# Start-up rework: in-order scheduling of the opening, weight splits and input squares paced through the first projection blocks, and a shorter path to the first operands

A Trainium2 kernel in Tile, reviewed for correctness before it was run.

## The reference

~~~python
import jax, jax.numpy as jnp
from jax import lax
import numpy as np
D_MODEL = 2048
BATCH = 1
SEQ = 256
DEPTH = 1
DEC_BATCH = 8
DEC_SEQ = 4
PAST_LEN = 2048
PAGE_SIZE = 128
CONV_DIM = D_MODEL // 2
CONV_GROUPS = 8
CONV_WIDTH = 3
SG_DIM = D_MODEL // 2
SG_GROUPS = 8
SG_HEAD = SG_DIM // SG_GROUPS
CHUNK = 128
D_FF = -(-8 * D_MODEL // (3 * 256)) * 256
N_MOD = 6
EPS = 1e-6
IN_SPLITS = (CONV_DIM, CONV_DIM, CONV_DIM, SG_DIM, SG_DIM, D_MODEL, D_MODEL)
IN_COLS = sum(IN_SPLITS)
kernel_name = "hybrid_shortconv_gmlp_decoder_step"
def _rms(x, gain):
    xf = x.astype(jnp.float32)
    y = xf * lax.rsqrt(jnp.mean(xf * xf, axis=-1, keepdims=True) + EPS)
    return (y * gain.astype(jnp.float32)).astype(x.dtype)
def _layer(x, c, conv_prefix, chunk, g_mix, g_ffn, w_ada, b_ada, w_in, w_conv, g_v, w_sg, b_sg,
           w_pa, w_pb, w_out, w_ffn_in, w_ffn_out):
    n, s, _ = x.shape
    mod = (jax.nn.silu(c) @ w_ada + b_ada).reshape(n, N_MOD, 1, D_MODEL)
    sh_m, sc_m, gt_m, sh_f, sc_f, gt_f = [mod[:, i] for i in range(N_MOD)]
    h = _rms(x, g_mix) * (1 + sc_m) + sh_m
    proj = h @ w_in
    idx = np.cumsum(IN_SPLITS)[:-1].tolist()
    b_gate, c_gate, hc, u, v, ga, gb = jnp.split(proj, idx, axis=-1)
    z = c_gate * hc
    zfull = jnp.concatenate([conv_prefix.astype(z.dtype), z], axis=1)
    conv = sum(w_conv[k] * zfull[:, k:k + s] for k in range(CONV_WIDTH))
    ya = b_gate * conv
    u = jax.nn.gelu(u)
    v = _rms(jax.nn.gelu(v), g_v)
    vg = v.reshape(n, s // chunk, chunk, SG_GROUPS, SG_HEAD)
    w_causal = jnp.tril(w_sg[:, :chunk, :chunk])
    sp = jnp.einsum('gts,bnsgc->bntgc', w_causal, vg) + b_sg[:, :chunk].T[None, None, :, :, None]
    yb = u * sp.reshape(n, s, SG_DIM)
    merged = jax.nn.sigmoid(ga) * (ya @ w_pa) + jax.nn.sigmoid(gb) * (yb @ w_pb)
    x = x + gt_m * (merged @ w_out)
    h2 = _rms(x, g_ffn) * (1 + sc_f) + sh_f
    gate, up = jnp.split(h2 @ w_ffn_in, 2, axis=-1)
    x = x + gt_f * ((jax.nn.silu(gate) * up) @ w_ffn_out)
    conv_state = zfull[:, -(CONV_WIDTH - 1):]
    v_rows = vg[:, -1]
    return x, conv_state, v_rows
def setup_inputs(seed: int = 0) -> dict:
    key = jax.random.key(seed)
    ks = jax.random.split(key, 24)
    nrm = lambda k, shape, scale: jax.random.normal(k, shape, jnp.float32) * scale
    L = DEPTH
    return {
        "x_prompt": nrm(ks[0], (BATCH, SEQ, D_MODEL), 1.0),
        "x_sample": nrm(ks[1], (DEC_BATCH, DEC_SEQ, D_MODEL), 1.0),
        "state_conv": nrm(ks[2], (L, DEC_BATCH, CONV_WIDTH - 1, CONV_DIM), 1.0),
        "c_prompt": nrm(ks[3], (BATCH, D_MODEL), 1.0),
        "c_sample": nrm(ks[4], (DEC_BATCH, D_MODEL), 1.0),
        "g_mix": 1.0 + nrm(ks[5], (L, D_MODEL), 0.02),
        "g_ffn": 1.0 + nrm(ks[6], (L, D_MODEL), 0.02),
        "w_ada": nrm(ks[7], (L, D_MODEL, N_MOD * D_MODEL), 0.5 * D_MODEL ** -0.5),
        "b_ada": nrm(ks[8], (L, N_MOD * D_MODEL), 0.02),
        "w_in": nrm(ks[9], (L, D_MODEL, IN_COLS), D_MODEL ** -0.5),
        "w_conv": nrm(ks[10], (L, CONV_WIDTH, CONV_DIM), CONV_WIDTH ** -0.5),
        "g_v": 1.0 + nrm(ks[11], (L, SG_DIM), 0.02),
        "w_sg": nrm(ks[12], (L, SG_GROUPS, CHUNK, CHUNK), CHUNK ** -0.5),
        "b_sg": 1.0 + nrm(ks[13], (L, SG_GROUPS, CHUNK), 0.02),
        "w_pa": nrm(ks[14], (L, CONV_DIM, D_MODEL), CONV_DIM ** -0.5),
        "w_pb": nrm(ks[15], (L, SG_DIM, D_MODEL), SG_DIM ** -0.5),
        "w_out": nrm(ks[16], (L, D_MODEL, D_MODEL), D_MODEL ** -0.5),
        "w_ffn_in": nrm(ks[17], (L, D_MODEL, 2 * D_FF), D_MODEL ** -0.5),
        "w_ffn_out": nrm(ks[18], (L, D_FF, D_MODEL), D_FF ** -0.5),
        "g_final": 1.0 + nrm(ks[19], (D_MODEL,), 0.02),
    }
def reference(x_prompt, x_sample, state_conv, c_prompt, c_sample, g_mix, g_ffn, w_ada, b_ada,
              w_in, w_conv, g_v, w_sg, b_sg, w_pa, w_pb, w_out, w_ffn_in, w_ffn_out, g_final):
    xp, xs = x_prompt, x_sample
    conv_p, conv_s, sgv_p, sgv_s = [], [], [], []
    for l in range(DEPTH):
        params = (g_mix[l], g_ffn[l], w_ada[l], b_ada[l], w_in[l], w_conv[l], g_v[l], w_sg[l],
                  b_sg[l], w_pa[l], w_pb[l], w_out[l], w_ffn_in[l], w_ffn_out[l])
        zero_prefix = jnp.zeros((xp.shape[0], CONV_WIDTH - 1, CONV_DIM), xp.dtype)
        xp, cp, vp = _layer(xp, c_prompt, zero_prefix, CHUNK, *params)
        xs, cs, vs = _layer(xs, c_sample, state_conv[l], xs.shape[1], *params)
        conv_p.append(cp); conv_s.append(cs); sgv_p.append(vp); sgv_s.append(vs)
    y_prompt = _rms(xp, g_final)
    y_sample = _rms(xs, g_final)
    return (y_prompt, y_sample, jnp.stack(conv_p), jnp.stack(conv_s), jnp.stack(sgv_p), jnp.stack(sgv_s))
_drawn_inputs = setup_inputs
def setup_inputs(seed=0):
    import zlib
    import numpy as np
    out = dict(_drawn_inputs(seed))
    spreads = {}
    factors = {'g_ffn': 8.0, 'g_v': 7.889, 'b_sg': 24.519, 'g_final': 8.369}
    for name, (base, spread) in spreads.items():
        noise = np.random.default_rng([zlib.crc32(name.encode()), seed]).standard_normal(out[name].shape)
        drawn = base * np.exp(spread * noise) if base else spread * noise
        out[name] = __import__('jax').numpy.asarray(drawn.astype(out[name].dtype))
    for name, factor in factors.items():
        out[name] = (out[name] * factor).astype(out[name].dtype)
    return out
~~~

## The kernel before

This version passed the check below.

~~~python
import numpy as np
import concourse.bass as bass
from concourse import mybir
F32 = mybir.dt.float32
F32R = mybir.dt.float32r
BF16 = mybir.dt.bfloat16
ALU = mybir.AluOpType
AF = mybir.ActivationFunctionType
P = 128
D = 2048
T = 288
TP = 256
TU = T + 10
NB = 8
NS = 4
NC = 9
DFF = 5632
SLOTS = 92
RAW = 7
SEG = 4
SPB = 4
GK = 0.7978845608028654
GC = 0.044715
EPS = 1e-6
C_BADA, C_GMIX, C_SEL, C_SELK, C_ID, C1_END = np.cumsum([0, 96, 16, 36, 18, 128]).tolist()
C_GFFN, C_GFIN, C_WCONV, C_STATE, C_MASK, C_MASKS, C2_END = np.cumsum([0, 16, 16, 24, 128, 128, 32]).tolist()
ADA_UNITS = [
    ("aA", (16, 16, 0, 0), 2, 4),
    ("aC", (18, 18, 2, 2), 3, 2),
    ("aD", (21, 21, 5, 5), 3, 2),
    ("aE", (24, 28, 8, 12), 4, 1),
    ("a2", (32, 36, 40, 44), 4, 1),
    ("a3", (48, 52, 56, 60), 4, 1),
    ("a4", (64, 68, 72, 76), 4, 1),
    ("a5", (80, 84, 88, 92), 4, 1),
]
TB = (0, 128, 160)
ROOTLESS = 32
LATER = 48
XCUT = (0, 2, 6, 10, 14, 16)
STREAMS = {
    "wA": (0, 2, 8),
    "wB": (2, 3, 4),
    "wX": (5, 3, 4),
    "wC": (2, 6, 2),
    "wD": (8, 8, 2),
    "pa": (0, 8, 2),
    "pb": (0, 8, 2),
    "wo": (0, 16, 1),
    "fk": (0, 4, 4),
    "fi": (0, 16, 1),
    "f0": (0, 11, 1),
    "f1": (11, 11, 1),
    "f2": (22, 11, 1),
    "f3": (33, 11, 1),
}
def decoder_kernel(tc, d):
    nc = tc.nc
    from contextlib import ExitStack
    with ExitStack() as es:
        def pool(name, bufs=1, **kw):
            return es.enter_context(tc.tile_pool(name=name, bufs=bufs, **kw))
        pc = pool("const")
        pw = pool("wstream")
        pslot = pool("slots", SLOTS)
        ptmp = pool("tmp", 5)
        pps = pool("psum", 4, space=bass.MemoryType.PSUM)
        with tc.manual_schedule(engines={nc.tensor.engine}):
            _body(tc, nc, d, pc, pw, pslot, ptmp, pps)
def _body(tc, nc, d, pc, pw, pslot, ptmp, pps):
    ids = [0]
    def nm(s):
        ids[0] += 1
        return f"{s}_{ids[0]}"
    def const(name, shape, dt=F32):
        return pc.tile(shape, dt, tag=name, name=name)
    def slot(dt=F32, shape=(P, T)):
        return pslot.tile(list(shape), dt, tag="s", name=nm("s"), padded_shape=[P, TU])
    def tmp(n=T):
        return ptmp.tile([P, n], F32, tag="t", name=nm("t"), padded_shape=[P, TU])
    def psmain():
        return pps.tile([P, 512], F32, tag="main", name=nm("pm"), bufs=4)
    def psmisc():
        return pps.tile([P, 512], F32, tag="misc", name=nm("px"), bufs=3)
    V, A, G, PE, SY = nc.vector, nc.scalar, nc.gpsimd, nc.tensor, nc.sync
    ct = const("ct", [P, 16, NC])
    A.dma_start(ct, d["c"])
    cp1 = const("cp1", [P, C1_END])
    A.dma_start(cp1, d["cpack1"])
    cp = const("cp", [P, C2_END])
    bada = cp1[:, C_BADA : C_BADA + 96]
    gmix = cp1[:, C_GMIX : C_GMIX + 16]
    gffn = cp[:, C_GFFN : C_GFFN + 16]
    gfin = cp[:, C_GFIN : C_GFIN + 16]
    wconv = cp[:, C_WCONV : C_WCONV + 24].rearrange("p (m k) -> p m k", k=3)
    state = cp[:, C_STATE : C_STATE + 128].rearrange("p (m b k) -> p m b k", m=8, k=2)
    ident = cp1[:, C_ID : C_ID + 128]
    mask = cp[:, C_MASK : C_MASK + 128]
    masks = cp[:, C_MASKS : C_MASKS + 32]
    sel = cp1[:, C_SEL : C_SEL + 36]
    selk = cp1[:, C_SELK : C_SELK + 18]
    x = const("x", [P, 16, T])
    def load_x(i):
        a, b = XCUT[i : i + 2]
        SY.dma_start(x[:, a:b, :], d["x"][:, a:b, :])
    ones = const("ones", [P, P])
    V.memset(ones, 1.0)
    mhalf = const("mhalf", [P, 16])
    V.memset(mhalf, -0.5)
    cs = const("cs", [P, 16, 32])
    V.memset(cs, 0.0)
    ctt = const("ctt", [P, 16, NC])
    A.activation(ctt, ct, AF.Tanh, scale=0.5)
    V.scalar_tensor_tensor(ctt, ctt, 1.0, ct, ALU.add, ALU.mult)
    V.tensor_scalar(cs[:, :, :NC], ctt, 0.5, None, ALU.mult)
    mod = const("mod", [P, 96, NC])
    gm1 = const("gm1", [P, 16, NC])
    gm2 = const("gm2", [P, 16, NC])
    zout = const("zout", [P, 8, 18])
    class SquareSum:
        def __init__(self):
            self.acc, self.last = None, None
        def add(self, a):
            q = tmp() if self.last is not None else ptmp.tile([P, T], F32, tag="acc", name=nm("acc"), bufs=1)
            A.activation(q, a, AF.Square)
            if self.last is not None:
                if self.acc is None:
                    self.acc = self.last
                else:
                    V.tensor_tensor(self.acc, self.acc, self.last, ALU.add)
            self.last = q
    def token_rstd(ss, n, half=False, gaps=None):
        got = {}
        steps = [lambda: sums(got, ss, 0), lambda: sums(got, ss, 3), lambda: roots(got, n, half)]
        for f, gap in zip(steps, gaps or (0, 0, 0)):
            if gaps:
                later(f, gap)
            else:
                f()
        return got
    def sums(got, ss, c):
        if c == 0:
            got["ps"] = psmisc()
        square_sum(got["ps"], ss.last if c else ss.acc, c, True, True)
    def square_sum(ps, a, c, first, last):
        for tb, o in enumerate(TB):
            PE.matmul(
                ps[:, c + tb : c + tb + 1],
                a[:, o : o + 128],
                ones[:, 0:1],
                start=first,
                stop=last,
                skip_group_check=True,
            )
    def roots(got, n, half, both=True):
        ps = got["ps"]
        r = got["r"] = ptmp.tile([P, 3], F32, tag="r", name=nm("r"), bufs=2)
        e = ptmp.tile([P, 3], F32, tag="e", name=nm("e"), bufs=2)
        V.tensor_scalar(e, ps[:, 0:3], 1.0 / n, EPS, ALU.mult, ALU.add)
        if both:
            V.scalar_tensor_tensor(e, ps[:, 3:6], 1.0 / n, e, ALU.mult, ALU.add)
        G.tensor_tensor(r, e, mhalf[:, 0:3], ALU.pow)
        if half:
            V.tensor_scalar(r, r, 0.5, None, ALU.mult)
    def rstd_bcast(got):
        r = got["r"]
        ps = psmisc()
        for tb in range(3):
            a = 0 if tb < 2 else 96
            PE.matmul(
                ps[:, TB[tb] + a : TB[tb] + 128],
                r[a:, tb : tb + 1].to_broadcast([P - a, P]),
                ident[a:, a:],
                start=True,
                stop=True,
            )
        return ps[:, :T]
    def triple(out, w, a, first, last):
        (wh, wl), (ah, al) = w, a
        PE.matmul(out, wh, ah, start=first, stop=False)
        PE.matmul(out, wh, al, start=False, stop=False)
        lh = PE.matmul(out, wl, ah, start=False, stop=last)
        since[0] += 1
        return lh
    pending, since = [], [0]
    def later(f, gap=0):
        if not pending:
            since[0] = 0
        pending.append((f, gap))
    def drain(force=False):
        while pending and (force or since[0] >= pending[0][1]):
            since[0] = 0
            pending.pop(0)[0]()
    def sam(ap):
        return ap.rearrange("p (b s) -> p b s", s=NS)
    def bc4(ap):
        return ap.unsqueeze(2).to_broadcast([P, NB, NS])
    def split(a, n=T):
        hi = slot(F32R, (P, n))
        A.copy(hi, a)
        lo = slot(F32R, (P, n))
        V.tensor_tensor(lo, a, hi.bitcast(F32), ALU.subtract)
        return hi, lo
    def normed(kt, rb):
        t = slot()
        V.tensor_tensor(t, x[:, kt, :], rb, ALU.mult)
        return t
    def modulate(ks, get, gm, sh0, out):
        hs, his = {}, {}
        def affine(k, t):
            h = tmp()
            hi = slot(F32R)
            A.activation(
                h[:, :TP], t[:, :TP], AF.Identity, bias=mod[:, sh0 + k, 0:1], scale=gm[:, k, 0:1]
            )
            V.tensor_tensor(sam(h[:, TP:]), sam(t[:, TP:]), bc4(gm[:, k, 1:]), ALU.mult)
            V.tensor_tensor(sam(h[:, TP:]), sam(h[:, TP:]), bc4(mod[:, sh0 + k, 1:]), ALU.add)
            A.copy(hi, h)
            hs[k], his[k] = h, hi
        def finish_(k):
            lo = slot(F32R)
            V.tensor_tensor(lo, hs[k], his[k].bitcast(F32), ALU.subtract)
            out[k] = (his[k], lo)
        ts = {}
        n = len(ks)
        for i in range(n + 2):
            if i < n:
                ts[i] = get(ks[i])
            if 1 <= i <= n:
                affine(ks[i - 1], ts.pop(i - 1))
            if i >= 2:
                finish_(ks[i - 2])
    def residual(m, ps, gt0):
        t = tmp()
        V.tensor_tensor(sam(t[:, TP:]), sam(ps[:, TP:T]), bc4(mod[:, gt0 + m, 1:]), ALU.mult)
        V.scalar_tensor_tensor(x[:, m, :TP], ps[:, :TP], mod[:, gt0 + m, 0:1], x[:, m, :TP], ALU.mult, ALU.add)
        V.tensor_tensor(x[:, m, TP:], t[:, TP:], x[:, m, TP:], ALU.add)
    def gelu2(a):
        q = tmp()
        A.activation(q, a, AF.Square)
        V.tensor_scalar(q, q, GC, 1.0, ALU.mult, ALU.add)
        V.tensor_tensor(q, q, a, ALU.mult)
        A.activation(q, q, AF.Tanh, scale=GK)
        V.scalar_tensor_tensor(a, q, 1.0, a, ALU.add, ALU.mult)
    class Step:
        defer = False
        raw = None
        parts = None
    class Ada(Step):
        cur = {}
        def __init__(self, unit, blk):
            self.name, self.fb, self.nq, self.nk = unit
            self.blk = blk
        def load(self):
            self.ks = 2 if self.fb[0] == self.fb[1] else 1
            n = self.nk * 512 * self.nq // self.ks
            self.raw = pw.tile([P, n], F32, tag="raw", name=nm("raw"), bufs=RAW, padded_shape=[P, 2048])
            w = 1024 if self.name == "aA" else n
            for o in range(0, n, w):
                SY.dma_start(self.raw[:, o : o + w], d[self.name][self.blk][:, o : o + w])
        def split(self):
            pass
        half = None
        def run(self):
            w, ks = self.nq * 128, self.ks
            if self.blk == 0:
                Ada.cur[self.name] = pps.tile([P, 512], F32, tag="ada", name=nm("ada"), bufs=1)
            acc = Ada.cur[self.name]
            for k in range(self.nk // ks):
                if self.half and 2 * k * ks == self.nk:
                    self.half()
                for j in range(4):
                    kt = self.blk * self.nk + k * ks + j % ks
                    o = (k * 4 + j) * w
                    PE.matmul(
                        acc[32 * j : 32 * j + 32, :w],
                        cs[:, kt, :],
                        self.raw[:, o : o + w],
                        start=(kt < ks),
                        stop=(kt >= 16 - ks),
                        tile_position=(0, 32 * j),
                        skip_group_check=True,
                    )
            if (self.blk + 1) * self.nk == 16 and not self.defer:
                self.tail()
        def tail(self, gap=3):
            w, ks, acc = self.nq * 128, self.ks, Ada.cur[self.name]
            ev = ptmp.tile([P, 512], F32, tag="ev", name=nm("ev"), bufs=1)
            A.copy(ev[:, :w], acc[:, :w])
            def rest():
                ps = psmisc()
                sl, ng = (sel, 4) if ks == 1 else (selk, 2)
                c = ng * NC
                for q in range(self.nq):
                    PE.matmul(ps[:, c * q : c * q + c], ev[:, 128 * q : 128 * q + 128], sl, start=True, stop=True)
                pv = ps[:, : c * self.nq].rearrange("p (q j i) -> p q j i", j=ng, i=NC)
                for j in range(ng):
                    f, nq = self.fb[j * ks], self.nq
                    V.tensor_tensor(
                        mod[:, f : f + nq, :],
                        pv[:, :, j, :],
                        bada[:, f : f + nq].unsqueeze(2).to_broadcast([P, nq, NC]),
                        ALU.add,
                    )
            if gap:
                later(rest, gap)
            else:
                rest()
    class Blk(Step):
        def __init__(self, name, idx, rhs, sink):
            self.name, self.idx, self.rhs, self.sink = name, idx, rhs, sink
            self.k0, self.nk, self.nm = STREAMS[name]
        def load(self):
            n = self.nk * self.nm * 128
            self.raw = pw.tile([P, n], F32, tag="raw", name=nm("raw"), bufs=RAW, padded_shape=[P, 2048])
            for a in range(0, n, self.cut or n):
                e = min(n, a + (self.cut or n))
                SY.dma_start(self.raw[:, a:e], d[self.name][self.idx][:, a:e])
        cut, width, outer = None, T, False
        def split(self, most=99):
            n = self.nk * self.nm
            nseg = -(-n // SEG)
            per = -(-n // nseg)
            self.parts = self.parts or []
            for s in range(len(self.parts), n, per):
                if most == 0:
                    return
                most -= 1
                e = min(n, s + per)
                w = (e - s) * 128
                hi = pw.tile([P, w], F32R, tag="hi", name=nm("hi"), bufs=SPB, padded_shape=[P, SEG * 128])
                A.copy(hi, self.raw[:, s * 128 : e * 128])
                lo = pw.tile([P, w], F32R, tag="lo", name=nm("lo"), bufs=SPB, padded_shape=[P, SEG * 128])
                V.tensor_tensor(lo, self.raw[:, s * 128 : e * 128], hi.bitcast(F32), ALU.subtract)
                for i in range(e - s):
                    self.parts.append((hi[:, i * 128 : i * 128 + 128], lo[:, i * 128 : i * 128 + 128]))
        def run(self):
            if self.outer:
                return self.run_outer()
            for j in range(self.nm):
                ps = psmain()
                for k in range(self.nk):
                    triple(
                        ps[:, : self.width], self.parts[j * self.nk + k], self.rhs(self.k0 + k), k == 0, k == self.nk - 1
                    )
                    if k < self.nk - 1:
                        drain()
                self.sink(self.idx * self.nm + j, ps)
                drain()
        def run_outer(self):
            pss = [psmain() for _ in range(self.nm)]
            h = self.nk // 2
            for k0 in (0, h):
                for j, ps in enumerate(pss):
                    for k in range(k0, k0 + h):
                        triple(ps[:, :T], self.parts[j * self.nk + k], self.rhs(self.k0 + k), k == 0, k == self.nk - 1)
            for j, ps in enumerate(pss):
                self.sink(self.idx * self.nm + j, ps)
            drain()
    class KBlk(Blk):
        def run(self):
            if self.idx == 0:
                S["kps"] = [psmain() if j else psmisc() for j in range(self.nm)]
            nb = 16 // self.nk
            for k in range(self.nk):
                ah, al = self.rhs(self.idx * self.nk + k)
                first, last = self.idx + k == 0, self.idx == nb - 1 and k == self.nk - 1
                for j in range(self.nm):
                    ps = S["kps"][j]
                    self.last = triple(ps[:, :TU], self.parts[k * self.nm + j], (ah, al), first, last)
                    if not last:
                        drain()
            if self.idx == nb - 1:
                drain(True)
                for j, ps in enumerate(S.pop("kps")):
                    self.sink(j, ps)
    class Do(Step):
        def __init__(self, f, gap=0):
            self.f, self.gap = f, gap
        def load(self):
            pass
        split = load
        def run(self):
            self.f()
    units = {u[0]: u for u in ADA_UNITS}
    def ada(name):
        u = units[name]
        return [Ada(u, b) for b in range(16 // u[3])]
    S = {}
    wb = const("wb", [P, 288], BF16)
    G.memset(wb, 1.0)
    idle = psmain()
    def warm(n):
        for _ in range(n):
            PE.matmul(idle[:, :T], wb[:, :P], wb, start=True, stop=True)
    def squares1():
        qs = []
        for i in range(4):
            q = pw.tile([P, 2048], F32, tag="raw", name=nm("q"), bufs=RAW)
            qs.append(q)
        def part_of(q, o, n):
            return q[:, o * T : (o + n) * T].rearrange("p (k t) -> p k t", t=T)
        q0, q4 = part_of(qs[3], 2, 2), part_of(qs[3], 0, 2)
        q1, q2, q3 = (part_of(q, 0, 4) for q in qs[:3])
        for i, q in enumerate((q0, q1, q2, q3, q4)):
            a, b = XCUT[i : i + 2]
            A.activation(q, x[:, a:b, :], AF.Square)
        V.tensor_tensor(q1[:, 0:2], q1[:, 0:2], q0, ALU.add)
        V.tensor_tensor(q1, q1, q2, ALU.add)
        V.tensor_tensor(q1, q1, q3, ALU.add)
        S["sq"] = [q1[:, i] for i in range(4)] + [q4[:, i] for i in range(2)]
    def sums1():
        got = S["r1"] = {"ps": psmisc()}
        qs = S.pop("sq")
        for i, q in enumerate(qs):
            for tb, o in enumerate(TB):
                PE.matmul(
                    got["ps"][:, tb : tb + 1],
                    q[:, o : o + 128],
                    ones[:, 0:1],
                    start=i + tb == 0,
                    stop=False,
                    skip_group_check=True,
                )
        roots(got, D, False, False)
    def norm1():
        ps = rstd_bcast(S["r1"])
        S["rb1"] = ptmp.tile([P, T], F32, tag="rb", name=nm("rb"), bufs=1)
        A.copy(S["rb1"], ps)
        mk_h1(0, 2, False).run()
    h1, xe = {}, {}
    def mk_xe():
        gm_of(0, 2)
        for k in range(2):
            a = tmp(TU)
            hi = slot(F32R, (P, TU))
            V.memset(a[:, T + NC :], 0.0)
            A.activation(a[:, :TP], x[:, k, :TP], AF.Copy, scale=gm1[:, k, 0:1])
            V.tensor_tensor(sam(a[:, TP:T]), sam(x[:, k, TP:]), bc4(gm1[:, k, 1:]), ALU.mult)
            V.tensor_copy(a[:, T : T + NC], mod[:, k, :])
            A.copy(hi, a)
            lo = slot(F32R, (P, TU))
            V.tensor_tensor(lo, a, hi.bitcast(F32), ALU.subtract)
            xe[k] = (hi, lo)
    def gm_of(k0, k1):
        V.scalar_tensor_tensor(
            gm1[:, k0:k1, :],
            mod[:, 16 + k0 : 16 + k1, :],
            1.0,
            gmix[:, k0:k1].unsqueeze(2).to_broadcast([P, k1 - k0, NC]),
            ALU.add,
            ALU.mult,
        )
    def mk_h1(k0, k1, gm=True):
        def f():
            if gm:
                gm_of(k0, k1)
            modulate(range(k0, k1), lambda k: normed(k, S["rb1"]), gm1, 0, h1)
        return Do(f)
    part, raws = {}, {}
    def sinkA(m, ps):
        t = slot(shape=(P, TU) if m < ROOTLESS else (P, T))
        part[m] = t[:, :T]
        w = T
        if m < ROOTLESS:
            raws[m], w = t, TU
        if m % 2:
            A.copy(t[:, :w], ps[:, :w])
        else:
            V.tensor_copy(t[:, :w], ps[:, :w])
    def rescale(m0, m1):
        def f():
            for m in range(m0, m1):
                t = raws.pop(m)
                G.tensor_tensor(t[:, :T], t[:, :T], S["rb1"], ALU.mult)
                A.activation(t[:, :TP], t[:, :TP], AF.Identity, bias=t[:, T : T + 1])
                V.tensor_tensor(sam(t[:, TP:T]), sam(t[:, TP:T]), bc4(t[:, T + 1 : T + NC]), ALU.add)
        return Do(f, None)
    def sinkB(m, ps):
        V.tensor_tensor(part[m], ps[:, :T], part[m], ALU.add)
    ya, yb, u2 = {}, {}, {}
    vn, wsg = {}, {}
    def sinkD(m, ps):
        a = part[m]
        V.tensor_tensor(a, ps[:, :T], a, ALU.add)
        if 32 <= m < 40:
            gelu2(a)
            if m == 32:
                S["accv"] = SquareSum()
            S["accv"].add(a)
        elif 24 <= m < 32:
            gelu2(a)
            u2[m - 24] = a
        elif m >= 40:
            A.activation(a, a, AF.Tanh, scale=0.5)
        elif m >= 16:
            mix_conv(m - 16)
    def mix_conv(j):
        b, c, hc = part.pop(j), part.pop(8 + j), part.pop(16 + j)
        z = tmp()
        V.tensor_tensor(z, c, hc, ALU.mult)
        V.tensor_copy(zout[:, j, 0:2], z[:, TP - 2 : TP])
        V.tensor_copy(zout[:, j, 2:].rearrange("p (b k) -> p b k", k=2), sam(z[:, TP:])[:, :, 2:])
        zs = ptmp.tile([P, NB, 6], F32, tag="zs", name=nm("zs"), bufs=2)
        V.tensor_copy(zs[:, :, 0:2], state[:, j])
        V.tensor_copy(zs[:, :, 2:], sam(z[:, TP:]))
        o = tmp()
        w = [wconv[:, j, k : k + 1] for k in range(3)]
        V.tensor_scalar(o[:, :TP], z[:, :TP], w[2], None, ALU.mult)
        V.scalar_tensor_tensor(o[:, 1:TP], z[:, : TP - 1], w[1], o[:, 1:TP], ALU.mult, ALU.add)
        V.scalar_tensor_tensor(o[:, 2:TP], z[:, : TP - 2], w[0], o[:, 2:TP], ALU.mult, ALU.add)
        os = sam(o[:, TP:])
        V.tensor_scalar(os, zs[:, :, 2:], w[2], None, ALU.mult)
        V.scalar_tensor_tensor(os, zs[:, :, 1:5], w[1], os, ALU.mult, ALU.add)
        V.scalar_tensor_tensor(os, zs[:, :, 0:4], w[0], os, ALU.mult, ALU.add)
        V.tensor_tensor(o, o, b, ALU.mult)
        ya[j] = split(o)
        if j == 7:
            SY.dma_start(d["o_z"], zout)
    def v_stats():
        S["rv"] = token_rstd(S["accv"], 4096, True, (1, 1, 0))
        S["gv"] = []
        for i in range(4):
            t = slot(shape=(P, 256))
            SY.dma_start(t, d["gv"][:, 256 * i : 256 * i + 256])
            S["gv"].append(t)
    def v_transpose():
        def one(i, tb):
            def f():
                rv = S["rv"]["r"]
                o = 96 if tb == 2 else 0
                ps = psmisc()
                for q in range(2):
                    a = part[32 + 2 * i + q]
                    PE.transpose(ps[:, 128 * q : 128 * q + 128], a[:, TB[tb] : TB[tb] + 128], ident)
                t = slot(shape=(P, 256))
                V.scalar_tensor_tensor(
                    t[o:], ps[o:, :256], rv[o:, tb : tb + 1], S["gv"][i][o:], ALU.mult, ALU.mult
                )
                vn[tb, i] = t
                if tb == 1:
                    SY.dma_start(d["o_vp"][:, 256 * i : 256 * i + 256], t)
                if tb == 2:
                    SY.dma_start(d["o_vs"][:, 256 * i : 256 * i + 256], t[96:])
                    for q in range(2):
                        part.pop(32 + 2 * i + q)
            return f
        for i in range(4):
            for tb in range(3):
                later(one(i, tb), 2)
    def sg_load():
        for i in range(4):
            t = slot(shape=(P, 256))
            SY.dma_start(t, d["wsg"][:, 256 * i : 256 * i + 256])
            tv = t.rearrange("p (g t) -> p g t", g=2)
            G.tensor_tensor(tv, tv, mask.unsqueeze(1).to_broadcast([P, 2, P]), ALU.mult)
            b = slot(shape=(P, 256))
            SY.dma_start(b, d["bsg"][:, 256 * i : 256 * i + 256])
            wsg[i] = (tv, b.rearrange("p (g t) -> p g t", g=2))
        t = slot(shape=(P, 256))[96:]
        SY.dma_start(t, d["wsgs"])
        tv = t.rearrange("p (g t) -> p g t", g=8)
        G.tensor_tensor(tv, tv, masks[96:].unsqueeze(1).to_broadcast([32, 8, 32]), ALU.mult)
        wsg["s"] = tv
    def spatial(g):
        def f():
            i, q = g // 2, g % 2
            sl = slice(128 * q, 128 * q + 128)
            w, b = wsg[i]
            ps = psmisc()
            PE.matmul(ps[:, 0:128], vn[0, i][:, sl], w[:, q, :], start=True, stop=True)
            PE.matmul(ps[:, 128:256], vn[1, i][:, sl], w[:, q, :], start=True, stop=True)
            PE.matmul(ps[:, 256:288], vn[2, i][96:, sl], wsg["s"][:, g, :], start=True, stop=True)
            t = tmp()
            V.tensor_tensor(
                t[:, :TP].rearrange("p (n t) -> p n t", n=2),
                ps[:, :TP].rearrange("p (n t) -> p n t", n=2),
                b[:, q, :].unsqueeze(1).to_broadcast([P, 2, P]),
                ALU.add,
            )
            V.tensor_tensor(
                sam(t[:, TP:]), sam(ps[:, TP:T]), b[:, q, :NS].unsqueeze(1).to_broadcast([P, NB, NS]), ALU.add
            )
            V.scalar_tensor_tensor(t, t, 0.5, u2[g], ALU.mult, ALU.mult)
            yb[g] = split(t)
            part.pop(24 + g)
            if q:
                wsg.pop(i)
                for tb in range(3):
                    vn.pop((tb, i))
        return Do(f)
    m1, mg = {}, {}
    def sink_pa(m, ps):
        a = part.pop(40 + m)
        V.scalar_tensor_tensor(a, a, 1.0, ps[:, :T], ALU.add, ALU.mult)
        m1[m] = a
    def sink_pb(m, ps):
        b = part.pop(56 + m)
        V.scalar_tensor_tensor(b, b, 1.0, ps[:, :T], ALU.add, ALU.mult)
        a = m1.pop(m)
        V.tensor_tensor(a, a, b, ALU.add)
        mg[m] = split(a)
    def half_gt():
        V.tensor_scalar(mod[:, 32:48, :], mod[:, 32:48, :], 0.5, None, ALU.mult)
    def sink_wo(m, ps):
        residual(m, ps, 32)
        if m == 0:
            S["acc2"] = SquareSum()
        S["acc2"].add(x[:, m, :])
        if m == 8:
            V.scalar_tensor_tensor(
                gm2, mod[:, 64:80, :], 1.0, gffn.unsqueeze(2).to_broadcast([P, 16, NC]), ALU.add, ALU.mult
            )
        for k in range(2 * m - 16, 2 * m - 14) if m >= 8 else ():
            a = tmp(TU)
            A.activation(a[:, :TP], x[:, k, :TP], AF.Copy, scale=gm2[:, k, 0:1])
            G.tensor_tensor(sam(a[:, TP:T]), sam(x[:, k, TP:]), bc4(gm2[:, k, 1:]), ALU.mult)
            G.tensor_copy(a[:, T : T + NC], mod[:, 48 + k, :])
            G.memset(a[:, T + NC :], 0.0)
            xg[k] = split(a, TU)
    h2, xg = {}, {}
    def rstd2():
        S["r2"] = token_rstd(S["acc2"], D, gaps=(6, 3, 0))
    def norm2():
        ps = rstd_bcast(S["r2"])
        S["rb2"] = ptmp.tile([P, T], F32, tag="rb", name=nm("rb"), bufs=1)
        A.copy(S["rb2"], ps)
    def mk_h2(k0, k1):
        def f():
            modulate(range(k0, k1), lambda k: normed(k, S["rb2"]), gm2, 48, h2)
        return Do(f)
    act = {}
    def sink_fi(i, ps):
        f, up = i // 2, i % 2
        if not up:
            S["gate"] = ps
            return
        pg = S.pop("gate")
        t = tmp()
        A.activation(t, pg[:, :T], AF.Tanh, scale=0.5)
        V.scalar_tensor_tensor(t, t, 1.0, pg[:, :T], ALU.add, ALU.mult)
        V.scalar_tensor_tensor(t, t, 0.5, ps[:, :T], ALU.mult, ALU.mult)
        act[f] = split(t)
    def sink_fk(i, ps):
        w = ptmp.tile([P, NC], F32, tag="w9", name=nm("w9"), bufs=2)
        A.copy(w, ps[:, T : T + NC])
        t = slot()
        V.tensor_tensor(t, ps[:, :T], S["rb2"], ALU.mult)
        V.tensor_scalar(t[:, :TP], t[:, :TP], w[:, 0:1], None, ALU.add)
        V.tensor_tensor(sam(t[:, TP:]), sam(t[:, TP:]), bc4(w[:, 1:]), ALU.add)
        sink_fi(i, t)
    def sink_fo(q):
        def f(m, ps):
            residual(m, ps, 80)
            if q == 3:
                if m == 0:
                    S["acc3"] = SquareSum()
                S["acc3"].add(x[:, m, :])
                A.activation(x[:, m, :], x[:, m, :], AF.Copy, scale=gfin[:, m : m + 1])
        return f
    def finish():
        rb = rstd_bcast(token_rstd(S["acc3"], D))
        cuts = (0, 1, 2, 4, 6, 8, 10, 12, 14, 16)
        for i, j in zip(cuts, cuts[1:]):
            v = x[:, i:j, :]
            V.tensor_tensor(v, v, rb.unsqueeze(1).to_broadcast([P, j - i, T]), ALU.mult)
            SY.dma_start(d["o_y"][:, i:j, :], v)
    rh1 = h1.__getitem__
    def at(main, plan):
        out, n = [], 0
        for s in main:
            out.append(s)
            if isinstance(s, Blk):
                n += 1
                out += plan.pop(n, [])
        assert not plan
        return out
    aA, aC, aD, aE = ada("aA"), ada("aC"), ada("aD"), ada("aE")
    aA[3].defer = True
    wA = [Blk("wA", i, (xe if i < ROOTLESS // 8 else h1).__getitem__, sinkA) for i in range(9)]
    wB = [Blk("wB", i, rh1, lambda m, ps: sinkB(LATER + m, ps)) for i in range((72 - LATER) // 4)]
    wX = [Blk("wX", i, rh1, lambda m, ps: sinkB(LATER + m, ps)) for i in range((72 - LATER) // 4)]
    wC = [Blk("wC", i, rh1, sinkB) for i in range(LATER // 2)]
    for b in wA[: ROOTLESS // 8]:
        b.width = TU
    wA[0].cut, wA[1].cut, wA[2].cut = 512, 1024, 1024
    steps = [Do(lambda: warm(36)), aA[0], Do(lambda: warm(10)), aA[1], Do(lambda: warm(14)), aA[2], Do(lambda: warm(16)), aA[3]]
    steps += [Do(lambda: warm(2)), Do(lambda: aA[3].tail(0)), Do(mk_xe), Do(lambda: warm(12))]
    def root():
        later(sums1, 8)
        later(norm1, 6)
    plan = {2: [Do(root, None)], 6: aC[:4], 8: aC[4:] + [mk_h1(2, 5)]}
    for i in range(4):
        plan[5 + i] = [rescale(8 * i, 8 * i + 8)] + plan.get(5 + i, [])
    steps += at(wA, plan)
    steps += at(wB, {2: aD[:4], 4: aD[4:] + [mk_h1(5, 8)]})
    steps += at(wX + wC, {3: aE[:4], 8: aE[4:8], 13: aE[8:12], 18: aE[12:] + [mk_h1(8, 12), mk_h1(12, 16)]})
    def wD(m0, m1):
        return [Blk("wD", i, rh1, sinkD) for i in range(m0 // 2, m1 // 2)]
    first = wD(32, 40)
    first[0].outer = True
    steps2 = first + wD(24, 26) + [Do(v_stats)] + wD(26, 32)
    for j in range(0, 8, 2):
        steps2 += wD(j, j + 2) + wD(8 + j, 10 + j) + wD(16 + j, 18 + j)
    steps2 += wD(40, 44) + [Do(v_transpose)] + wD(44, 72) + [Do(sg_load)]
    sp = {2 + i // 2 + i % 2 * 0: [] for i in range(8)}
    for g in range(8):
        sp[2 + g // 2].append(spatial(g))
    steps2 += at([Blk("pa", i, ya.__getitem__, sink_pa) for i in range(8)], sp)
    steps2 += [Blk("pb", i, yb.__getitem__, sink_pb) for i in range(8)]
    steps2 += [Blk("wo", i, mg.__getitem__, sink_wo) for i in range(16)]
    a2, a3, a4, a5 = ada("a2"), ada("a3"), ada("a4"), ada("a5")
    visits = [a2[:4], a2[4:8], a2[8:12], a2[12:] + [Do(half_gt)]]
    visits += [a3[:4], a3[4:8], a3[8:12], a3[12:], a4[:4], a4[4:8], a4[8:12], a4[12:]]
    steps += at(steps2, dict(zip((2, 7, 12, 17, 22, 26, 30, 34, 39, 44, 49, 54), visits)))
    steps.append(Do(rstd2))
    def ffin(q):
        fi = [Blk("fi", i - 4, h2.__getitem__, lambda j, ps: sink_fi(j + 4, ps)) for i in range(max(4, 22 * q), 22 * q + 22)]
        return fi
    def ffout(q):
        return [Blk(f"f{q}", i, act.__getitem__, sink_fo(q)) for i in range(16)]
    fk = [KBlk("fk", i, xg.__getitem__, sink_fk) for i in range(4)]
    nxt = ffin(1)
    steps += [fk[0], Do(norm2, 6), mk_h2(0, 6), fk[1], mk_h2(6, 11), fk[2], mk_h2(11, 16), fk[3]]
    steps += at(ffin(0) + nxt[:2], {2: a5[:4], 6: a5[4:8], 10: a5[8:12], 14: a5[12:]})
    for q in range(3):
        steps += ffout(q) + nxt[2:]
        nxt = ffin(q + 2) if q < 2 else []
        steps += nxt[:2]
    steps += ffout(3) + [Do(finish, None)]
    AHEAD = RAW
    n = len(steps)
    stream = [s for s in steps if not isinstance(s, Do)]
    pos = {id(s): i for i, s in enumerate(stream)}
    for s in stream[:4]:
        s.load()
    load_x(0)
    for s in stream[4:6]:
        s.load()
    load_x(1)
    load_x(2)
    stream[6].load()
    load_x(3)
    load_x(4)
    squares1()
    SY.dma_start(cp, d["cpack2"])
    blks = [s for s in stream if isinstance(s, Blk)]
    nxt, cur = 0, 0
    for s in steps:
        if isinstance(s, Do):
            if pending and s.gap is not None:
                later(s.run, s.gap)
            else:
                s.run()
            continue
        i = pos[id(s)]
        if i + AHEAD < len(stream):
            stream[i + AHEAD].load()
        while (
            nxt < len(blks)
            and blks[nxt].raw is not None
            and nxt <= cur + 1
            and not (blks[nxt].defer and blks[nxt] is not s)
        ):
            blks[nxt].split()
            nxt += 1
        s.run()
        if isinstance(s, Blk):
            cur += 1
def _pack(w, k0, nk, nmt):
    c = w.shape[1]
    b = w[k0 * P : (k0 + nk) * P].reshape(nk, P, c // (nmt * P), nmt, P)
    return np.ascontiguousarray(b.transpose(2, 1, 3, 0, 4)).reshape(c // (nmt * P), P, nmt * nk * P)
def _feat(v):
    return np.ascontiguousarray(v.reshape(-1, P).T)
def kernel(**inputs):
    import concourse.bacc as _bacc
    import concourse.tile as _tile
    from concourse.bass_utils import run_bass_kernel_spmd as _run
    a = {k: np.asarray(v) for k, v in inputs.items()}
    arr = {}
    xall = np.concatenate([a["x_prompt"][0], a["x_sample"].reshape(NB * NS, D)], 0)
    arr["x"] = np.ascontiguousarray(xall.reshape(T, 16, P).transpose(2, 1, 0))
    call = np.concatenate([a["c_prompt"], a["c_sample"]], 0)
    arr["c"] = np.ascontiguousarray(call.reshape(NC, 16, P).transpose(2, 1, 0))
    wsg = a["w_sg"][0]
    tt = np.arange(P)
    mask = (tt[:, None] <= tt[None, :]).astype(np.float32)
    r = np.arange(32)
    masks = np.zeros((P, 32), np.float32)
    masks[96:] = (r[:, None] // NS == r[None, :] // NS) & (r[:, None] <= r[None, :])
    sel = np.zeros((P, 36), np.float32)
    selk = np.zeros((P, 18), np.float32)
    for j in range(4):
        for i in range(NC):
            sel[32 * j + i, NC * j + i] = 1
            selk[32 * j + i, NC * (j // 2) + i] = 1
    arr["cpack1"] = np.ascontiguousarray(np.concatenate([_feat(a["b_ada"][0]), _feat(a["g_mix"][0]), sel, selk, np.eye(P, dtype=np.float32)], 1))
    arr["cpack2"] = np.ascontiguousarray(
        np.concatenate(
            [
                _feat(a["g_ffn"][0]),
                _feat(a["g_final"]),
                a["w_conv"][0].reshape(3, 8, P).transpose(2, 1, 0).reshape(P, 24),
                a["state_conv"][0].reshape(NB, 2, 8, P).transpose(3, 2, 0, 1).reshape(P, 128),
                mask,
                masks,
            ],
            1,
        )
    )
    arr["gv"] = np.ascontiguousarray(np.broadcast_to(a["g_v"][0][None], (P, 1024)))
    arr["bsg"] = np.ascontiguousarray(np.broadcast_to(a["b_sg"][0].reshape(1, 1024), (P, 1024)))
    arr["wsg"] = np.ascontiguousarray(wsg.transpose(2, 0, 1)).reshape(P, 1024)
    ws4 = wsg[:, :NS, :NS].transpose(2, 0, 1)
    arr["wsgs"] = np.ascontiguousarray(np.tile(ws4, (NB, 1, NB))).reshape(32, 256)
    wada = a["w_ada"][0]
    for name, fb, nq, nk in ADA_UNITS:
        w = nq * P
        cols = [wada[:, f * P : f * P + w].reshape(16, P, w) for f in fb]
        if fb[0] == fb[1]:
            s = np.stack([c[j % 2 :: 2] for j, c in enumerate(cols)], 2)
            nk //= 2
        else:
            s = np.stack(cols, 2)
        nb = s.shape[0] // nk
        s = s.reshape(nb, nk, P, 4 * w).transpose(0, 2, 1, 3)
        arr[name] = np.ascontiguousarray(s).reshape(nb, P, nk * 4 * w)
    src = {
        "wA": a["w_in"][0],
        "wB": a["w_in"][0][:, LATER * P :],
        "wX": a["w_in"][0][:, LATER * P :],
        "wC": a["w_in"][0][:, : LATER * P],
        "wD": a["w_in"][0],
        "pa": a["w_pa"][0],
        "pb": a["w_pb"][0],
        "wo": a["w_out"][0],
    }
    wfi = a["w_ffn_in"][0].reshape(D, 2, DFF // P, P)
    src["fi"] = np.ascontiguousarray(wfi.transpose(0, 2, 1, 3)).reshape(D, 2 * DFF)
    for q in range(4):
        src[f"f{q}"] = a["w_ffn_out"][0]
    fk = src["fi"][:, : 4 * P].reshape(4, 4, P, 4 * P).transpose(0, 2, 1, 3)
    arr["fk"] = np.ascontiguousarray(fk).reshape(4, P, 16 * P)
    src["fi"] = src["fi"][:, 4 * P :]
    for name, (k0, nk, nmt) in STREAMS.items():
        if name != "fk":
            arr[name] = _pack(src[name], k0, nk, nmt)
    outs = {"o_y": (P, 16, T), "o_z": (P, 8, 18), "o_vp": (P, 1024), "o_vs": (32, 1024)}
    nc = _bacc.Bacc("TRN2", target_bir_lowering=False, num_devices=1, dynamic_dma_scratch_size=1024)
    d = {}
    for k, v in arr.items():
        d[k] = nc.dram_tensor(f"in_{k}", v.shape, mybir.dt.from_np(v.dtype), kind="ExternalInput").ap()
    for k, s in outs.items():
        d[k] = nc.dram_tensor(k, s, F32, kind="ExternalOutput").ap()
    with _tile.TileContext(nc) as tc:
        decoder_kernel(tc, d)
    res = _run(nc, [{f"in_{k}": v for k, v in arr.items()}], core_ids=[0]).results[0]
    y = res["o_y"].reshape(P, 16, T).transpose(2, 1, 0).reshape(T, D)
    z = res["o_z"].reshape(P, 8, 18).transpose(2, 1, 0).reshape(18, 1024)
    return (
        np.ascontiguousarray(y[:TP]).reshape(1, TP, D),
        np.ascontiguousarray(y[TP:]).reshape(NB, NS, D),
        np.ascontiguousarray(z[:2]).reshape(1, 1, 2, 1024),
        np.ascontiguousarray(z[2:]).reshape(1, NB, 2, 1024),
        np.ascontiguousarray(res["o_vp"]).reshape(1, 1, P, 8, P),
        np.ascontiguousarray(res["o_vs"]).reshape(1, NB, NS, 8, P),
    )
~~~

## The change

The change shortens the opening, up to the fourth `wA` block. Scalar, vector and sync instructions there are issued in program order. The weight splits of `wA[0]` to `wA[3]`, and the first half of `wA[4]`'s, are cut into segments that follow the output tiles through a `pace` hook. The squares of `x` for the first RMS move from one early burst into the same hook and use two `raw` tiles instead of four. `mk_xe` writes the rounded high part straight from `x` and overlaps the ada tail, and the first weight segment is loaded before `x`.

~~~diff
--- before.py
+++ after.py
@@ -1,4 +1,5 @@
+import contextlib
 import numpy as np
 import concourse.bass as bass
 from concourse import mybir
 F32 = mybir.dt.float32
@@ -282,12 +283,15 @@
                         skip_group_check=True,
                     )
             if (self.blk + 1) * self.nk == 16 and not self.defer:
                 self.tail()
-        def tail(self, gap=3):
+        def tail(self, gap=3, scaled=None, copied=None):
             w, ks, acc = self.nq * 128, self.ks, Ada.cur[self.name]
             ev = ptmp.tile([P, 512], F32, tag="ev", name=nm("ev"), bufs=1)
             A.copy(ev[:, :w], acc[:, :w])
+            if copied:
+                warm(2)
+                copied()
             def rest():
                 ps = psmisc()
                 sl, ng = (sel, 4) if ks == 1 else (selk, 2)
                 c = ng * NC
@@ -301,23 +305,25 @@
                         pv[:, :, j, :],
                         bada[:, f : f + nq].unsqueeze(2).to_broadcast([P, nq, NC]),
                         ALU.add,
                     )
+                    if scaled and j == 0:
+                        scaled()
             if gap:
                 later(rest, gap)
             else:
                 rest()
     class Blk(Step):
         def __init__(self, name, idx, rhs, sink):
             self.name, self.idx, self.rhs, self.sink = name, idx, rhs, sink
             self.k0, self.nk, self.nm = STREAMS[name]
-        def load(self):
+        def load(self, a0=0, a1=None):
             n = self.nk * self.nm * 128
-            self.raw = pw.tile([P, n], F32, tag="raw", name=nm("raw"), bufs=RAW, padded_shape=[P, 2048])
-            for a in range(0, n, self.cut or n):
+            self.raw = self.raw or pw.tile([P, n], F32, tag="raw", name=nm("raw"), bufs=RAW, padded_shape=[P, 2048])
+            for a in range(a0, a1 or n, self.cut or n):
                 e = min(n, a + (self.cut or n))
                 SY.dma_start(self.raw[:, a:e], d[self.name][self.idx][:, a:e])
-        cut, width, outer = None, T, False
+        cut, width, outer, pace = None, T, False, None
         def split(self, most=99):
             n = self.nk * self.nm
             nseg = -(-n // SEG)
             per = -(-n // nseg)
@@ -345,8 +351,10 @@
                     )
                     if k < self.nk - 1:
                         drain()
                 self.sink(self.idx * self.nm + j, ps)
+                if self.pace:
+                    self.pace(j)
                 drain()
         def run_outer(self):
             pss = [psmain() for _ in range(self.nm)]
             h = self.nk // 2
@@ -393,23 +401,28 @@
     def warm(n):
         for _ in range(n):
             PE.matmul(idle[:, :T], wb[:, :P], wb, start=True, stop=True)
     def squares1():
-        qs = []
-        for i in range(4):
-            q = pw.tile([P, 2048], F32, tag="raw", name=nm("q"), bufs=RAW)
-            qs.append(q)
+        qa, qb = (pw.tile([P, 2048], F32, tag="raw", name=nm("q"), bufs=RAW) for _ in range(2))
+        for q in (qa, qb):
+            G.memset(q[:, 7 * T : 7 * T + 1], 0.0)
         def part_of(q, o, n):
             return q[:, o * T : (o + n) * T].rearrange("p (k t) -> p k t", t=T)
-        q0, q4 = part_of(qs[3], 2, 2), part_of(qs[3], 0, 2)
-        q1, q2, q3 = (part_of(q, 0, 4) for q in qs[:3])
-        for i, q in enumerate((q0, q1, q2, q3, q4)):
-            a, b = XCUT[i : i + 2]
-            A.activation(q, x[:, a:b, :], AF.Square)
-        V.tensor_tensor(q1[:, 0:2], q1[:, 0:2], q0, ALU.add)
-        V.tensor_tensor(q1, q1, q2, ALU.add)
-        V.tensor_tensor(q1, q1, q3, ALU.add)
+        q1, q0, q2, q4 = part_of(qa, 0, 4), part_of(qa, 4, 2), part_of(qb, 0, 4), part_of(qb, 4, 2)
+        def square(q, i):
+            return lambda: A.activation(q, x[:, XCUT[i] : XCUT[i + 1], :], AF.Square)
+        def add(o, q):
+            return lambda: V.tensor_tensor(o, o, q, ALU.add)
         S["sq"] = [q1[:, i] for i in range(4)] + [q4[:, i] for i in range(2)]
+        return {
+            (0, 5): square(q0, 0),
+            (1, 1): square(q1, 1),
+            (1, 3): add(q1[:, 0:2], q0),
+            (1, 4): square(q2, 2),
+            (1, 6): add(q1, q2),
+            (2, 1): square(q2, 3),
+            (2, 3): lambda: (square(q4, 4)(), add(q1, q2)()),
+        }
     def sums1():
         got = S["r1"] = {"ps": psmisc()}
         qs = S.pop("sq")
         for i, q in enumerate(qs):
@@ -429,20 +442,35 @@
         A.copy(S["rb1"], ps)
         mk_h1(0, 2, False).run()
     h1, xe = {}, {}
     def mk_xe():
-        gm_of(0, 2)
-        for k in range(2):
-            a = tmp(TU)
+        end = tmp(2 * (TU - TP)).rearrange("p (k t) -> p k t", k=2)
+        V.memset(end[:, :, T + NC - TP :], 0.0)
+        def scaled(k):
             hi = slot(F32R, (P, TU))
-            V.memset(a[:, T + NC :], 0.0)
-            A.activation(a[:, :TP], x[:, k, :TP], AF.Copy, scale=gm1[:, k, 0:1])
-            V.tensor_tensor(sam(a[:, TP:T]), sam(x[:, k, TP:]), bc4(gm1[:, k, 1:]), ALU.mult)
-            V.tensor_copy(a[:, T : T + NC], mod[:, k, :])
-            A.copy(hi, a)
+            A.activation(hi[:, :TP], x[:, k, :TP], AF.Copy, scale=gm1[:, k, 0:1])
             lo = slot(F32R, (P, TU))
-            V.tensor_tensor(lo, a, hi.bitcast(F32), ALU.subtract)
             xe[k] = (hi, lo)
+        def ends(k):
+            V.tensor_tensor(sam(end[:, k, : T - TP]), sam(x[:, k, TP:]), bc4(gm1[:, k, 1:]), ALU.mult)
+            V.tensor_copy(end[:, k, T - TP : T - TP + NC], mod[:, k, :])
+            V.tensor_copy(xe[k][0][:, TP:], end[:, k, :])
+        def rest(k):
+            hi, lo = xe[k]
+            V.scalar_tensor_tensor(
+                lo[:, :TP], x[:, k, :TP], gm1[:, k, 0:1], hi[:, :TP].bitcast(F32), ALU.mult, ALU.subtract
+            )
+            V.tensor_tensor(lo[:, TP:], end[:, k, :], hi[:, TP:].bitcast(F32), ALU.subtract)
+        def weights(n):
+            wA[0].split(n)
+        aA[3].tail(0, lambda: gm_of(0, 2), lambda: weights(1))
+        for f in (scaled, ends):
+            f(0)
+        rest(0)
+        scaled(1)
+        ends(1)
+        rest(1)
+        weights(1)
     def gm_of(k0, k1):
         V.scalar_tensor_tensor(
             gm1[:, k0:k1, :],
             mod[:, 16 + k0 : 16 + k1, :],
@@ -682,13 +710,22 @@
     wX = [Blk("wX", i, rh1, lambda m, ps: sinkB(LATER + m, ps)) for i in range((72 - LATER) // 4)]
     wC = [Blk("wC", i, rh1, sinkB) for i in range(LATER // 2)]
     for b in wA[: ROOTLESS // 8]:
         b.width = TU
-    wA[0].cut, wA[1].cut, wA[2].cut = 512, 1024, 1024
+    wA[0].cut, wA[1].cut, wA[2].cut, wA[3].cut = 512, 1024, 1024, 1024
+    def paced(i):
+        def f(j):
+            if j % 2 == 0:
+                wA[i if j < 4 else i + 1].split(1)
+            if (i, j) in S["paced"]:
+                S["paced"].pop((i, j))()
+        return f
+    for i in range(4):
+        wA[i].pace = paced(i)
     steps = [Do(lambda: warm(36)), aA[0], Do(lambda: warm(10)), aA[1], Do(lambda: warm(14)), aA[2], Do(lambda: warm(16)), aA[3]]
-    steps += [Do(lambda: warm(2)), Do(lambda: aA[3].tail(0)), Do(mk_xe), Do(lambda: warm(12))]
+    steps += [Do(mk_xe), Do(lambda: warm(10))]
     def root():
-        later(sums1, 8)
+        later(sums1, 10)
         later(norm1, 6)
     plan = {2: [Do(root, None)], 6: aC[:4], 8: aC[4:] + [mk_h1(2, 5)]}
     for i in range(4):
         plan[5 + i] = [rescale(8 * i, 8 * i + 8)] + plan.get(5 + i, [])
@@ -731,23 +768,28 @@
     AHEAD = RAW
     n = len(steps)
     stream = [s for s in steps if not isinstance(s, Do)]
     pos = {id(s): i for i, s in enumerate(stream)}
+    head = contextlib.ExitStack()
+    head.enter_context(tc.manual_schedule(engines={A.engine, V.engine, SY.engine}))
     for s in stream[:4]:
         s.load()
+    stream[4].load(0, 512)
     load_x(0)
-    for s in stream[4:6]:
-        s.load()
+    stream[4].load(512)
+    S["paced"] = squares1()
+    stream[5].load()
     load_x(1)
     load_x(2)
     stream[6].load()
     load_x(3)
     load_x(4)
-    squares1()
     SY.dma_start(cp, d["cpack2"])
     blks = [s for s in stream if isinstance(s, Blk)]
     nxt, cur = 0, 0
     for s in steps:
+        if s is wA[3]:
+            head.close()
         if isinstance(s, Do):
             if pending and s.gap is not None:
                 later(s.run, s.gap)
             else:
@@ -759,11 +801,12 @@
         while (
             nxt < len(blks)
             and blks[nxt].raw is not None
             and nxt <= cur + 1
-            and not (blks[nxt].defer and blks[nxt] is not s)
+            and (blks[nxt] is s or not (blks[nxt].pace or getattr(s, "pace", None)))
         ):
-            blks[nxt].split()
+            if not blks[nxt].pace:
+                blks[nxt].split()
             nxt += 1
         s.run()
         if isinstance(s, Blk):
             cur += 1
~~~

## The check

The check is the build for the chip, then a run in the instruction-level simulator with its race detector on. The run must end, and the outputs must be finite and agree with the reference within bounds. The ways it can end:

A. it passes
B. a data race: two accesses to the same memory (SBUF, PSUM or DRAM) that nothing orders, a PSUM bank conflict among them
C. a semaphore race: a wait that different increments can meet, or an increment or clear that is not ordered with a wait and can change what the wait sees
D. deadlock or hang: instructions wait on each other for ever, whether the build finds the cycle, the simulator stops, or the run times out
E. NaN or inf turns up in an output or on the way
F. wrong values: finite, but they differ from the reference by more than the check allows
G. a read of memory that was never written or still holds another tile's data, or an access out of bounds
H. the build refuses the kernel: no space, an operand or instruction that the hardware rules do not allow, or a check of the builder such as low-precision accumulation
I. the chip stops the program with an error

## The review, before the run

**Slots of tag `raw` (7) against the in-order sync queue.** This is where a cycle could appear.
- First writes run aA0–3, wA0, qa, qb, wA1, wA2, wA3, wA4, wA5, aC0–3. The `G.memset(q[:, 7 * T : 7 * T + 1], 0.0)` calls claim qa and qb at once, on an engine left free.
- wA1–wA4 take the slots of aA0–aA3. Each is released by matmuls that need only loads earlier on the queue.
- x1 and x2 sit behind wA1; x3 and x4 sit behind wA2. They wait only for aA0 and aA1.
- The remaining five loads in the region (wA5, aC0–aC3) match five releases: wA0, wA1, wA2, qa, qb. All five fall before wA[3], and no work before those releases needs the five loads. There is no cycle, whether slots rotate or come from a free pool.

**Segments.** A block has 16 parts, so four segments of four parts, and each segment serves two output tiles.
- wA0 gets segments 0 and 1 in `mk_xe`, segment 2 after j=0 and segment 3 after j=2. They are used at j=0, 2, 4 and 6.
- After j=4 and j=6 the next block's segments 0 and 1 are made. wA3 does the same for wA4.
- `if not blks[nxt].pace: blks[nxt].split()` finishes wA4 from `len(self.parts)`, with no repeat and no gap.
- Tags `hi` and `lo` have four slots. The fifth segment comes after j=4, and segment 0 was last read at j=1. Every such reuse waits on earlier work, so in-order scalar and vector queues are safe.

**Squares.** q1 and q0 occupy columns 0–4T and 4T–6T of qa; q2 and q4 do the same in qb. Column 7T=2016 lies outside and is never read.
- q1 gathers x0, x1, x2 and x3; q4 holds x4. q2 is reused only after `add(q1, q2)`, an overlap that Tile orders.
- `later(sums1, 10)` starts counting just before wA2. Ten triples end at j=4, after the (2,3) callback has emitted the last square and add.
- `norm1` follows six triples later, at the end of j=7.

**`mk_xe`.** The `scaled` hook of `tail` fires after j=0, when mod[16:18] is written, which is all of `mod` that `gm_of(0, 2)` reads. mod[0:2] is written before `ends`.
- `end` is [P, 2, 42]. Columns 0–31, 32–40 and 41 are all written.
- hi is covered by scalar (:TP) and vector (TP:) writes, and lo by two vector writes (:TP and TP:). No byte is left unwritten.
- lo is x·g − hi, the same split as before without the stored intermediate. F32R operands still come from instructions that write F32R.

**Partial load.** `load(0, 512)` then `load(512)` covers 0, 512, 1024 and 1536 of 2048. Segment 0 reads exactly columns 0–511. `self.raw or pw.tile(...)` relies on a tile being truthy, which is the ordinary default.

**PSUM.** Tags `main`, `misc` and `ada` keep 4+3+1 banks. `idle` is last written by `warm(10)`, before wA0, so its slot is free for the fourth tile. The `warm(2)` moved into `tail` writes only `idle`. `sums1` keeps its single start in its bank, so its other columns overwrite first.

**Names and control flow.** `warm`, `aA` and `wA` are closures resolved after their definition. `aA[3].defer` keeps its tail to one call. Nothing is pending when `mk_xe` runs. `Ada` lacks `pace`, which `getattr` covers.

**Least trusted place.** The nested `tc.manual_schedule(engines={A.engine, V.engine, SY.engine})` inside the one for the tensor engine, closed part-way by `head.close()`. If nesting were refused the build would stop. If the inner set replaced the outer, Tile's dependencies should still keep the result. The contexts close in proper order, and the program order admits an execution.

Chances: A 0.80, B 0.02, C 0.02, D 0.06, E 0.01, F 0.03, G 0.02, H 0.03, I 0.01.

Forecast: A.

## The result

The version passed the check.

## An earlier try

An earlier version of this change deadlocked:

~~~text
DeadlockException: Deadlock detected!
Tile zs_924_4832 (needed by I-4833, InstTensorCopy from kernel.py::532) is waiting for a slot of tag 'zs' of pool 'tmp' (bufs=2); all of that tag's slots are held by zs_877_4560, zs_883_4605.
Tile q_12_126 (needed by I-362, InstActivation from kernel.py::411) is waiting for a slot of tag 'raw' of pool 'wstream' (bufs=7); all of that tag's slots are held by raw_13_166, raw_15_188, raw_16_212, raw_17_238, raw_29_294, raw_7_113, raw_8_118.
If the tiles on a line above must be live at the same time, raise bufs= for their tag or give some of them another tag.
  line 898, in kernel: with _tile.TileContext(nc) as tc:
~~~

From that version to this one:

~~~diff
--- before.py
+++ after.py
@@ -402,11 +402,12 @@
         for _ in range(n):
             PE.matmul(idle[:, :T], wb[:, :P], wb, start=True, stop=True)
     def squares1():
-        qs = [pw.tile([P, 2048], F32, tag="raw", name=nm("q"), bufs=RAW) for _ in range(4)]
+        qa, qb = (pw.tile([P, 2048], F32, tag="raw", name=nm("q"), bufs=RAW) for _ in range(2))
+        for q in (qa, qb):
+            G.memset(q[:, 7 * T : 7 * T + 1], 0.0)
         def part_of(q, o, n):
             return q[:, o * T : (o + n) * T].rearrange("p (k t) -> p k t", t=T)
-        q0, q4 = part_of(qs[3], 2, 2), part_of(qs[3], 0, 2)
-        q1, q2, q3 = (part_of(q, 0, 4) for q in qs[:3])
+        q1, q0, q2, q4 = part_of(qa, 0, 4), part_of(qa, 4, 2), part_of(qb, 0, 4), part_of(qb, 4, 2)
         def square(q, i):
             return lambda: A.activation(q, x[:, XCUT[i] : XCUT[i + 1], :], AF.Square)
         def add(o, q):
@@ -418,8 +419,8 @@
             (1, 3): add(q1[:, 0:2], q0),
             (1, 4): square(q2, 2),
             (1, 6): add(q1, q2),
-            (2, 1): square(q3, 3),
-            (2, 3): lambda: (square(q4, 4)(), add(q1, q3)()),
+            (2, 1): square(q2, 3),
+            (2, 3): lambda: (square(q4, 4)(), add(q1, q2)()),
         }
     def sums1():
         got = S["r1"] = {"ps": psmisc()}
@@ -768,23 +769,23 @@
     n = len(steps)
     stream = [s for s in steps if not isinstance(s, Do)]
     pos = {id(s): i for i, s in enumerate(stream)}
+    head = contextlib.ExitStack()
+    head.enter_context(tc.manual_schedule(engines={A.engine, V.engine, SY.engine}))
     for s in stream[:4]:
         s.load()
     stream[4].load(0, 512)
     load_x(0)
     stream[4].load(512)
+    S["paced"] = squares1()
     stream[5].load()
     load_x(1)
     load_x(2)
     stream[6].load()
     load_x(3)
     load_x(4)
-    S["paced"] = squares1()
     SY.dma_start(cp, d["cpack2"])
     blks = [s for s in stream if isinstance(s, Blk)]
     nxt, cur = 0, 0
-    head = contextlib.ExitStack()
-    head.enter_context(tc.manual_schedule(engines={A.engine, V.engine}))
     for s in steps:
         if s is wA[3]:
             head.close()
@@ -801,7 +802,7 @@
             nxt < len(blks)
             and blks[nxt].raw is not None
             and nxt <= cur + 1
-            and not (blks[nxt].pace and blks[nxt] is not s)
+            and (blks[nxt] is s or not (blks[nxt].pace or getattr(s, "pace", None)))
         ):
             if not blks[nxt].pace:
                 blks[nxt].split()
~~~

## Why

The check decides that the version holds. The earlier try shows which place was tight: the seven slots of tag `raw`.

**The earlier deadlock, counted out.** The first number in each name comes from the counter `nm`. Counted through the code, `idle` takes 1, aA0–aA3 take 2–5, wA0–wA2 take 6–8, and the four square tiles take 9–12. wA3 is `raw_13`, wA4 `raw_15`, wA5 `raw_16` and aC0 `raw_17`. After the tiles of `mk_xe`, aC1 is `raw_29`. So the seven holders are wA1–wA5, aC0 and aC1, and `q_12` is `qs[3]`, which held `q0`.

In code order, all seven holders are loaded before the waiter, the first square, `(0, 5): square(q0, 0)`. It runs at j=5 of wA0. Twelve tiles were therefore written ahead of `q_12`, and only aA0–aA3 and wA0 had been released.

The nearest release is wA1's. Its second segment is split at j=6 of wA0, and its last two at j=0 and j=2 of wA1. ScalarE was in program order, so those copies stood behind the square. The square waited for wA1's slot, and wA1's slot waited for copies queued after the square.

**What keeps it right now.** `G.memset(q[:, 7 * T : 7 * T + 1], 0.0)` makes the first write of qa and qb early. `squares1()` is called before `stream[5].load()`. The first seven holders are then aA0–3, wA0, qa and qb.

wA1–wA4 follow the releases of aA0–aA3. wA5 and aC0–aC3 follow wA0, wA1, wA2, qa and qb. None of those releases needs a load that is waiting.

A slot is given at the first write, not at `pw.tile`. Without the memset, qa's first write would again come after aC1's load. By count the same cycle returns, even with two tiles (not run).

**Two tiles for five squares.** `q2` is reused: `add(q1, q2)` at (1, 6) comes before `square(q2, 3)` at (2, 1). With those two swapped, the third chunk would be overwritten before it was added, giving wrong values (not run). `later(sums1, 10)` fires after j=4 of wA2, later than the last add at (2, 3). A gap small enough to fire before it would read incomplete sums in `q1` and a `q4` not yet written (not run).

**The split guard.** The earlier condition let wA4, which has no `pace`, split whole at the start of wA3. The order on tag `hi` (four slots) would be wA3 segments 0 and 1, wA4 segments 0–3, then wA3 segment 2. That last one would need a slot held by wA4, whose matmuls follow wA3's on the in-order PE.

By count this is a second cycle. The tool message does not list it, and it was not run alone. `getattr(s, "pace", None)` now stops it: wA4 gets segments 0 and 1 from wA3's hook at j=4 and j=6, and the rest at its own step.

**`mk_xe`.** The `scaled` hook fires at j == 0, after `mod[:, 16:18]` is written, and it runs `gm_of(0, 2)`, which reads those columns. `hi` and `lo` are each written in two pieces, `:TP` and `TP:`, which cover all 298 columns.

**Not settled.** Three things changed together between the two versions: early claims on fewer tiles, the sync queue in program order, and the guard. No run isolates any one of them. The `zs` line of the message looks like a consequence. Its first write needs only `state`, so it can run far ahead, and `zs` still has `bufs=2` in the passing version.

## On a chip

Nothing shown says whether the opening is any faster on a chip. The Trainium skill's page on TensorE's clock gate says warm-up follows a free-running activity window, so the effect of the changed `warm` counts can vary from run to run. How closely F32R products on silicon match the simulator rests on nothing shown.

## The review in hindsight

The forecast was right. The deciding step was the slot count for `raw`: "The `G.memset(q[:, 7 * T : 7 * T + 1], 0.0)` calls claim qa and qb at once", followed by matching five later loads to five releases. The reported deadlock lay in exactly that place, and the list of first writes tells the two versions apart there.

One real gap remains. For wA4 the review said "with no repeat and no gap" and treated `getattr` only as cover for `Ada` lacking `pace`. It did not ask why the condition also tests the current step. Ordering the `hi` segments as they would come without that test would have shown that it keeps wA4's four segments from going ahead of wA3's last two.

The place it trusted least, the nested `manual_schedule`, gave no trouble. The `raw` slots deserved that mention more.

## What to carry to other kernels

When scratch tiles share a tag with a prefetched stream, list the first writes of that tag in code order, and for each one past the slot count name the release it needs. If an engine is put in program order, check that no instruction waiting for a slot stands ahead, on that engine, of the reads that would free it. Moving a `tile()` call does not by itself change the order in which slots are given; an early first write, such as a small memset on a free engine, does. When splits are paced across blocks, check that a later block cannot take the segment slots the current block still needs.
